# A change to a kernel

A Trainium2 kernel in raw Bass. Each change is traced through the code before it is run; then its result is given, and at the end why.

## The inputs

From the reference program:

~~~python
D_MODEL = 2048
BATCH = 1
SEQ = 256
DEPTH = 1
DEC_BATCH = 8
DEC_SEQ = 4
PAST_LEN = 2048
PAGE_SIZE = 128
N_HEADS = 16
HEAD_DIM = 64
ATTN_WIDTH = N_HEADS * HEAD_DIM
POOL_WIDTH = D_MODEL - ATTN_WIDTH
IN_WIDTH = 3 * ATTN_WIDTH + POOL_WIDTH
POOL_WINDOWS = (2, 4, 8, 16)
N_POOL_GROUPS = len(POOL_WINDOWS)
POOL_GROUP_WIDTH = POOL_WIDTH // N_POOL_GROUPS
POOL_BUF = max(POOL_WINDOWS) - 1
DILATED = ((128, 1), (512, 4), (2048, 16))
MAX_WINDOW = max(w for w, _ in DILATED)
QBLOCK = 128
NUM_BUCKETS = 32
MAX_DISTANCE = MAX_WINDOW
N_GROUPS = 4
EXPERTS_PER_GROUP = 4
N_EXPERTS = N_GROUPS * EXPERTS_PER_GROUP
TOP_K_INNER = 2
D_EXPERT = 512
EPS = 1e-6
SCALE = HEAD_DIM ** -0.5
NEG_INF = -1e30
kernel_name = 'hymba_pool_dilated_hmoe_step'
_drawn_inputs = setup_inputs
def setup_inputs(seed: int = 0) -> dict:
    key = jax.random.key(seed)
    ks = jax.random.split(key, 24)
    win_buf = min(MAX_WINDOW, PAST_LEN)
    nrm = jax.random.normal
    def w(k, shape, fan_in):
        return nrm(k, shape, jnp.float32) * fan_in ** -0.5
    return {
        'x_prompt': nrm(ks[0], (BATCH, SEQ, D_MODEL), jnp.float32),
        'x_sample': nrm(ks[1], (DEC_BATCH, DEC_SEQ, D_MODEL), jnp.float32),
        'cache_k': nrm(ks[2], (DEPTH, DEC_BATCH, win_buf, N_HEADS, HEAD_DIM), jnp.float32),
        'cache_v': nrm(ks[3], (DEPTH, DEC_BATCH, win_buf, N_HEADS, HEAD_DIM), jnp.float32),
        'state_pool': nrm(ks[4], (DEPTH, DEC_BATCH, POOL_BUF, POOL_WIDTH), jnp.float32),
        'rel_bias': 0.5 * nrm(ks[5], (NUM_BUCKETS, N_HEADS), jnp.float32),
        'ln1_w': 1.0 + 0.1 * nrm(ks[6], (DEPTH, D_MODEL), jnp.float32),
        'w_in': w(ks[7], (DEPTH, D_MODEL, IN_WIDTH), D_MODEL),
        'q_norm_w': 1.0 + 0.1 * nrm(ks[8], (DEPTH, HEAD_DIM), jnp.float32),
        'k_norm_w': 1.0 + 0.1 * nrm(ks[9], (DEPTH, HEAD_DIM), jnp.float32),
        'w_pool': w(ks[10], (DEPTH, N_POOL_GROUPS, POOL_GROUP_WIDTH, POOL_GROUP_WIDTH), POOL_GROUP_WIDTH),
        'pool_scale': 1.0 + 0.1 * nrm(ks[11], (DEPTH, POOL_WIDTH), jnp.float32),
        'w_o': w(ks[12], (DEPTH, D_MODEL, D_MODEL), D_MODEL),
        'ln2_w': 1.0 + 0.1 * nrm(ks[13], (DEPTH, D_MODEL), jnp.float32),
        'w_router_group': w(ks[14], (DEPTH, D_MODEL, N_GROUPS), D_MODEL),
        'b_router_group': 0.01 * nrm(ks[15], (DEPTH, N_GROUPS), jnp.float32),
        'w_router_expert': w(ks[16], (DEPTH, D_MODEL, N_EXPERTS), D_MODEL),
        'b_router_expert': 0.01 * nrm(ks[17], (DEPTH, N_EXPERTS), jnp.float32),
        'w_gate': w(ks[18], (DEPTH, N_EXPERTS, D_MODEL, D_EXPERT), D_MODEL),
        'w_up': w(ks[19], (DEPTH, N_EXPERTS, D_MODEL, D_EXPERT), D_MODEL),
        'w_down': w(ks[20], (DEPTH, N_EXPERTS, D_EXPERT, D_MODEL), D_EXPERT),
    }
def setup_inputs(seed=0):
    import zlib
    import numpy as np
    out = dict(_drawn_inputs(seed))
    spreads = {}
    factors = {'q_norm_w': 2.925, 'b_router_group': 64.0, 'b_router_expert': 9.675}
    for name, (base, spread) in spreads.items():
        noise = np.random.default_rng([zlib.crc32(name.encode()), seed]).standard_normal(out[name].shape)
        drawn = base * np.exp(spread * noise) if base else spread * noise
        out[name] = __import__('jax').numpy.asarray(drawn.astype(out[name].dtype))
    for name, factor in factors.items():
        out[name] = (out[name] * factor).astype(out[name].dtype)
    return out
~~~

## The kernel

This version passes the check below. Parts that the changes do not touch are left out, as marked.

~~~python
from contextlib import ExitStack
import math
import numpy as np
import concourse.bass as bass
from concourse import mybir
from concourse.alu_op_type import AluOpType as ALU
F32 = mybir.dt.float32
I32 = mybir.dt.int32
BF16 = mybir.dt.bfloat16
ACT = mybir.ActivationFunctionType
AX = mybir.AxisListType
P = 128
D = 2048
DC = D // P
# ... lines 15 to 17 left out
CHUNKS = [(0, 128), (128, 128), (256, 32)]
H, HD = 16, 64
PAIRS = H // 2
AW = H * HD
PW = D - AW
# ... lines 23 to 28 left out
EPS = 1e-6
# ... lines 30 to 56 left out
def shape_constants():
# ... lines 58 to 104 left out
    for k, (t0, n) in enumerate(CHUNKS):
# ... lines 106 to 112 left out
        self.eng, self.sem, self.n = eng, sem, 0
# ... lines 114 to 129 left out
def build(nc, a, o, ctx):
    def sb(name, shape, dt=F32):
        return ctx.enter_context(nc.sbuf_tensor(name, shape, dt))
    def sem(name):
        return ctx.enter_context(nc.semaphore(name))
    ring = sb("ring", [P, SLOTS, SLOT])
    HT = sb("HT", [P, DC * TOK])
    X = sb("X", [P, 3 * D])
# ... lines 138 to 145 left out
    stat = sb("stat", [P, 160])
    pidx = sb("pidx", [P, 64], I32)
    gates = sb("gates", [P, (NQ + 4) * GV])
    PS = ctx.enter_context(nc.psum_tensor("PS", [P, 8, TILE], F32))
    hT = HT[:, :].rearrange("p (c t) -> p c t", t=TOK)
    x_rows = X[:, :].rearrange("p (c d) -> p c d", d=D)
# ... lines 152 to 159 left out
    relP = small[0:33, 572:588]
    sq_tmp = X[:, 0:2048]
    near_k = X[:, 2048:3072]
    gS = SF[0:H, 0:3, :].rearrange("p a n -> p (a n)")
# ... lines 164 to 181 left out
    T = ring[:, 4, :].rearrange("p (h n) -> p h n", h=H)
    c_one = ring[0:33, 5, 0:384]
    c_pool = ring[:, 5, 0:1792]
    wpool = ring[:, 5, 1792:3840].rearrange("p (g c e) -> p g c e", g=4, c=2)
    x1T = X[:, 0:DC * TOK].rearrange("p (c t) -> p c t", t=TOK)
    route = X[:, 4608:4608 + 653]
    R = X[:, 5264:5264 + 460]
    LG = X[0:20, 5728:5728 + TOK]
    Pm = Z[:, 2048:3200].rearrange("p (c k n) -> p c k n", c=3, k=3)
    GT = gates[:, 0:(NQ + 2) * GV].rearrange("p (n v) -> p n v", v=GV)
    GS = [gates[:, (NQ + 2 + n) * GV:(NQ + 3 + n) * GV] for n in range(2)]
    XG = [X[:, n * D:(n + 1) * D] for n in range(2)]
    HTG = [v.rearrange("p (c t) -> p c t", t=4 * CAP) for v in (HT[:, 0:4096], Z[:, 4096:8192])]
    OUT = [Z[:, 8192 + 2048 * n:10240 + 2048 * n] for n in range(2)]
    SGT = [Z[:, 256 * n:256 * n + 256].rearrange("p (h t) -> p h t", t=P) for n in range(2)]
    SIL, HID = Z[:, 512:1024], Z[:, 1024:1536]
    HIDT = Z[:, 1536:2048].rearrange("p (f t) -> p f t", t=P)
    SR, SG = Z[:, 3200:3456], Z[:, 3456:3712]
    selb = [ranks[:, 2 * P + 12 + 16 * c:2 * P + 28 + 16 * c] for c in range(PASSES)]
    slot_no = route[:, 2 * P + 1:2 * P + 1 + CAP]
    g_scr = nc.dram_tensor("g_scr", (H, 384), F32).ap()
    q_scr = nc.dram_tensor("q_scr", (NS, AW), F32).ap()
    x1_scr = nc.dram_tensor("x1_scr", (TOK, D), F32).ap()
    landed = [sem(f"landed{s}") for s in range(SLOTS)]
    x_in = [sem(f"x_in{k}") for k in range(3)]
    const_in, state_in = sem("const_in"), sem("state_in")
    one_in, keys_in, T_in, pool_in = (sem(n) for n in ("one_in", "keys_in", "T_in", "pool_in"))
    g_stored, x_again, route_in, x1_stored = sem("g_stored"), sem("x_again"), sem("route_in"), sem("x1_stored")
    stored, pstored = sem("stored"), sem("pstored")
# ... lines 211 to 217 stand in the diff
    k_in, q_in = [sem(f"k_in{n}") for n in range(3)], [sem(f"q_in{n}") for n in range(2)]
    q_stored, near_in, k_used, q_zero = sem("q_stored"), sem("near_in"), sem("k_used"), sem("q_zero")
    sTq, sTk, sTq_moved, sTk_moved = (sem(n) for n in ("sTq", "sTk", "sTq_moved", "sTk_moved"))
    kt_turned, ktn, near_done, near_moved, new_done, new_moved = (
        sem(n) for n in ("kt_turned", "ktn", "near_done", "near_moved", "new_done", "new_moved"))
    scored, sm_in, sm_exp, sm_norm, sm_turned, ptn_moved, ptm_moved = (
        sem(n) for n in ("scored", "sm_in", "sm_exp", "sm_norm", "sm_turned", "ptn_moved", "ptm_moved"))
    v_in = [sem(f"v_in{n}") for n in range(2)]
    vn_in, o_zero, o_done, os_moved, sOT, ot_moved = (
        sem(n) for n in ("vn_in", "o_zero", "o_done", "os_moved", "sOT", "ot_moved"))
    d_done, d_moved, y_done, y_moved = (sem(n) for n in ("d_done", "d_moved", "y_done", "y_moved"))
    pT, qk_moved, pS, s_added, p_negmax, p_exp, p_inv, p_norm = (
        sem(n) for n in ("pT", "qk_moved", "pS", "s_added", "p_negmax", "p_exp", "p_inv", "p_norm"))
    pPT, ppt_moved, pO, po_moved = (sem(n) for n in ("pPT", "ppt_moved", "pO", "po_moved"))
    tables_in, down_part = sem("tables_in"), sem("down_part")
    wo_done, wo_moved = sem("wo_done"), sem("wo_moved")
    rl_done, rl_moved, lgT_done, expd = sem("rl_done"), sem("rl_moved"), sem("lgT_done"), sem("expd")
    exp_in, oh_ready, rank_done, pm_ready, idx_done, idx_ready, gates_ready = (
        sem(n) for n in ("exp_in", "oh_ready", "rank_done", "pm_ready", "idx_done", "idx_ready", "gates_ready"))
    idx_copied, pool_turn, rows_ready = sem("idx_copied"), sem("pool_turn"), sem("rows_ready")
    x1_turned, x1_moved = sem("x1_turned"), sem("x1_moved")
    gathered = [sem(f"gathered{n}") for n in range(2)]
    scattered = [sem(f"scattered{n}") for n in range(2)]
    htg_turned, htg_moved, gs_ready, y_init = (sem(n) for n in ("htg_turned", "htg_moved", "gs_ready", "y_init"))
    sr_ready, sgt_done, sgt_moved, sel_ready, erank_done, combined, out_moved = (
        sem(n) for n in ("sr_ready", "sgt_done", "sgt_moved", "sel_ready", "erank_done", "combined", "out_moved"))
    g0_used, u0_used, d0_used = sem("g0_used"), sem("u0_used"), sem("d0_used")
    gate_done, up_done, sil_ready, hid_ready = sem("gate_done"), sem("up_done"), sem("sil_ready"), sem("hid_ready")
    hidT_done, hidT_moved, down_done, out_rows = sem("hidT_done"), sem("hidT_moved"), sem("down_done"), sem("out_rows")
    w_in_t = a["w_in"][0].rearrange("(c p) n -> p c n", p=P)
    w_o_t = a["w_o"][0].rearrange("(c p) n -> p c n", p=P)
    xp_t = a["x_prompt"][0].rearrange("(c p) d -> p c d", p=P)
    xs_t = a["x_sample"].rearrange("b t d -> (b t) d")
    def load_columns(q, w_t, col, par):
        for half in range(2):
            s = 2 * par + half
            q.dma_start(ring[:, s, :].rearrange("p (c n) -> p c n", n=TILE),
                        w_t[:, half * 8:half * 8 + 8, col:col + TILE]).then_inc(landed[s], 16)
    def mid_rows(q, name, b, dst, done):
        q.dma_start(dst, a[name][0, b, PAST - 512:PAST - NEAR].rearrange("(s p) h d -> p s (h d)", p=P)).then_inc(done, 16)
    def far_rows(q, name, b, dst, done):
        src = a[name][0, b, 0:PAST - 512].rearrange("(s x j) h d -> x s j (h d)", j=16, x=32)
        for t in range(DEC_T):
            q.dma_start(dst[t:P:4, :, :], src[:, :, t, :]).then_inc(done, 16)
    def near_rows(q, name, b, dst, done):
# ... lines 263 to 268 stand in the diff
    BASE_WO = [4] * 4
    BASE_MOE = [n + 2 for n in BASE_WO] + [0, 0]
    @block.sync
    def _(sp):
        sp.dma_start(x_rows[:, 0, :], xp_t[:, 0, :]).then_inc(x_in[0], 16)
        sp.dma_start(x_rows[0:NS, 2, :], xs_t).then_inc(x_in[2], 16)
        sp.dma_start(x_rows[:, 1, :], xp_t[:, 1, :]).then_inc(x_in[1], 16)
        sp.dma_start(c_one, a["c_bias"]).then_inc(one_in, 16)
        for par in range(2):
            load_columns(sp, w_in_t, par * TILE, par)
        sp.dma_start(c_keys, a["c_keys"][:, 0:KCOLS]).then_inc(keys_in, 16)
        sp.dma_start(relB[32:41], a["c_keys"][32:41, KCOLS:KCOLS + P]).then_inc(keys_in, 16)
        sp.dma_start(relB[0:32].rearrange("p (b h) -> p b h", h=H),
                     a["small"][0:32, 572:588].unsqueeze(1).to_broadcast([32, DEC_B, H])).then_inc(keys_in, 16)
        def keys(n):
            (far_rows if n % 2 else mid_rows)(sp, "cache_k", n // 2, k_tile[n % 3], k_in[n % 3])
        def queries(b):
            for t in range(DEC_T):
                sp.dma_start(q_tile[b % 2][t:P:4, :],
                             q_scr[b * DEC_T + t:b * DEC_T + t + 1, :].to_broadcast([32, AW])).then_inc(q_in[b % 2], 16)
        keys(0)
# ... lines 290 to 295 stand in the diff
        queries(0)
        queries(1)
        for n in range(3, 2 * DEC_B):
            sp.wait_ge(k_used, n - 2)
            if n % 2 == 0 and n > 2:
                queries(n // 2)
            keys(n)
        sp.wait_ge(near_moved, DEC_B)
        sp.wait_ge(z_moved, 3 + 18)
        for t in range(DEC_T):
            sp.dma_start(v_new[32 * t:32 * t + 32, :], z[0:NS, 2, 2 * AW:3 * AW]).then_inc(vn_in, 16)
        def values(b):
            n = b % 2
            near_rows(sp, "cache_v", b, v_tile[n][:, 6, :], v_in[n])
            mid_rows(sp, "cache_v", b, v_tile[n][:, 0:3, :], v_in[n])
            far_rows(sp, "cache_v", b, v_tile[n][:, 3:6, :], v_in[n])
        sp.wait_ge(k_used, 2 * DEC_B - 1)
        sp.dma_start(state, a["state_pool"][0].rearrange("b r n -> (b r) n")).then_inc(state_in, 16)
        sp.wait_ge(k_used, 2 * DEC_B)
        sp.dma_start(c_pool, a["c_pool"]).then_inc(pool_in, 16)
        sp.dma_start(wpool, a["w_pool"][0].rearrange("g (c p) e -> p g c e", p=P)).then_inc(pool_in, 16)
        sp.wait_ge(g_stored, 16)
        sp.dma_start(T, bass.AP(g_scr.tensor, 0, [[1, P], [384, H], [1, 256]])).then_inc(T_in, 16)
        sp.wait_ge(proj_done, 28)
        values(0)
        sp.wait_ge(proj_done, 32)
        values(1)
        for b in range(2, DEC_B):
            sp.wait_ge(o_done, b - 1)
# ... lines 325 to 333 left out
        sp.dma_start(z[:, 0:2, 0:D], xp_t).then_inc(x_again, 16)
        sp.dma_start(z[0:NS, 2, 0:D], xs_t).then_inc(x_again, 16)
# ... lines 336 to 343 left out
        def experts(it, par8):
# ... lines 345 to 351 left out
            def rows(s, w, half):
                for e in range(2):
                    sp.dma_start(ring[:, s + e, :].rearrange("p (f n) -> p f n", n=D),
# ... lines 355 to 381 left out
    def _(pool):
# ... lines 383 to 386 left out
        for n, name in ((1, "k"), (2, "v")):
            if n == 2:
                pool.wait_ge(z_moved, 3 + 18)
# ... lines 390 to 393 left out
        pool.wait_ge(z_moved, 3 + 24)
# ... lines 395 to 408 left out
        def scatter(n, added):
            to = bass.IndirectOffsetOnAxis(ap=pidx[:, 54 + 2 * n:55 + 2 * n], axis=0)
            if added:
                return pool.indirect_dma_start(out=o["y"], out_offset=to, in_=XG[n], in_offset=None,
                                               compute_op=ALU.add)
# ... lines 414 to 432 left out
            stage_rows(n, 0, n, n + 1)
            gather(n)
        pool.wait_ge(y_init, 32)
        pool.wait_ge(idx_ready, 1)
        experts(0)
        experts(1, last=True)
        pool.wait_ge(gathered[0], 16 * 3)
        most = pool.value_load(pidx[0:1, 52:53], min_val=0, max_val=2 * TOK)
        with pool.If(most > P):
            gather(1)
            pool.wait_ge(rows_ready, PASSES)
            with pool.Fori(1, 2 * PASSES) as c:
                with pool.Fori(0, 2) as j:
                    experts(c * 2 + j, added=True)
            for n in range(2):
                pool.wait_ge(gathered[n], 16 * (4 * PASSES + 1))
    @block.scalar
    def _(act):
        act.dma_start(eye2[:, :], a["c_eye"]).then_inc(const_in, 16)
        act.dma_start(small[:, 0:588], a["small"]).then_inc(const_in, 16)
        act.sem_inc(zT_moved, 2)
        act.sem_inc(zT_turned, 2)
        act.wait_ge(root_in, 1)
        act.activation(stat[:, 114:115], stat[:, 3:4], ACT.Square).then_inc(tables_in, 1)
        for k in (0, 2, 1):
            m = CHUNKS[k][1]
            act.wait_ge(x_in[k], 16)
            act.activation(Z[0:m, k * D:(k + 1) * D], x_rows[0:m, k, 0:D], ACT.Square,
# ... lines 461 to 468 stand in the diff
        act.dma_start(g_scr, gS).then_inc(g_stored, 16)
        def block_out(i, q, done, turn0):
            act.wait_ge(done, 8 * i + (q + 1))
            act.wait_ge(zT_turned, 8 * i + (8 * turn0 + q + 1))
            act.activation(zTs[:, q % 2, :], PS[:, q % 2, 0:TOK], ACT.Copy).then_inc(zT_moved, 1)
        def head_roots(w):
            for part in range(2):
                act.wait_ge(root_in, 3 + 2 * w + part)
                v = stat[:, 16:48] if part else stat[0:NS, 48:64]
                act.activation(v, v, ACT.Sqrt).then_inc(roots, 1)
        def near_turned(b):
            for g in range(2):
                act.wait_ge(kt_turned, 2 * b + g + 1)
                act.activation(KT[:, g * TILE:(g + 1) * TILE], PS[:, 6 + g, :], ACT.Copy).then_inc(ktn, 1)
            if b + 1 < DEC_B:
                near_rows(act, "cache_k", b + 1, near_k, near_in)
        def near_scores(b):
            if b == 0:
                act.wait_ge(g_stored, 16)
            act.wait_ge(near_done, b + 1)
# ... lines 489 to 494 stand in the diff
            if q in (3, 7) and i < 3:
                load_columns(act, w_in_t, (2 * i + 2 + q // 7) * TILE, q // 7)
            if q in (4, 7):
                par = q // 7
# ... lines 499 to 505 stand in the diff
                act.wait_ge(sTq, 1)
                act.wait_ge(q_zero, 1)
                for e in range(2):
                    r = slice(64 * e, 64 * e + 64)
                    act.activation(Qall[r].rearrange("p a (b e t) -> p (a b) e t", e=2, t=4)[:, :, e, :],
                                   PS[r, 6, 0:256].rearrange("p (x t) -> p x t", t=4), ACT.Copy).then_inc(sTq_moved, 1)
            if g >= 11 and g % 2 and g < 27:
                near_turned((g - 11) // 2)
            if g >= 12 and g % 2 == 0 and g < 28:
                near_scores((g - 12) // 2)
            if g == 21:
                head_roots(1)
                act.wait_ge(const_in, 32)
                act.activation(stat[:, 112:113], eye[:, 0:1], ACT.Exp).then_inc(tables_in, 1)
            if g == 25:
                act.wait_ge(sTk, 1)
                act.activation(kTn, PS[:, 5, 256:512].rearrange("p (a t) -> p a t", t=NS), ACT.Copy).then_inc(sTk_moved, 1)
            if g == 27:
                act.wait_ge(new_done, 1)
                act.activation(SF[:, 7, :].rearrange("p (b a e) -> p b a e", a=PAIRS, e=2),
                               PS[:, 5, 128:256].rearrange("p (a b e) -> p b a e", b=DEC_B, e=2),
                               ACT.Copy).then_inc(new_moved, 1)
            if g == 29:
                act.wait_ge(tables_in, 2)
                act.wait_ge(sm_in, 4)
                act.activation(Pf, Pf, ACT.Exp).then_inc(sm_exp, 1)
        act.wait_ge(sm_turned, 1)
        act.activation(PTn.rearrange("p b (h t) -> p t b h", t=4),
                       PS[:, 5, :].rearrange("p (t b h) -> p t b h", t=4, h=H), ACT.Copy).then_inc(ptn_moved, 1)
        def heads_turned(i):
            act.wait_ge(pT, i + 1)
            act.activation(qT, PS[:, 6, 0:256], ACT.Copy, scale=SCALE).then_inc(qk_moved, 1)
            act.activation(kT, PS[:, 6, 256:512], ACT.Copy).then_inc(qk_moved, 1)
        def pool_out(k):
            act.wait_ge(y_done, k + 1)
            act.activation(hT[:, 8 + k, :], PS[:, 7, 0:TOK], ACT.Identity, scale=pscale[:, k:k + 1]).then_inc(y_moved, 1)
        heads_turned(0)
        for i in range(PAIRS):
# ... lines 544 to 546 left out
            act.activation(dT[i // 2 % 2][:, i % 2, :], PS[:, 7, 0:TOK], ACT.Copy).then_inc(d_moved, 1)
            act.wait_ge(p_negmax, i + 1)
            for par in range(2):
                for q, (c0, c1) in enumerate(((0, 128), (128, 384))):
                    n = 2 * par + q
                    act.activation(PP[:, par, c0:c1], PP[:, par, c0:c1], ACT.Exp, bias=stat[:, 68 + n:69 + n],
                                   accum_out=stat[:, 76 + n:77 + n]).then_inc(p_exp, 1)
# ... lines 554 to 557 left out
            act.activation(OS, PS[:, 4, 0:256], ACT.Copy).then_inc(os_moved, 1)
            act.wait_ge(pPT, i + 1)
            act.activation(PPT, PS[:, 0:2, 0:384], ACT.Copy).then_inc(ppt_moved, 1)
# ... lines 561 to 563 left out
            act.activation(hT[:, i, 0:SEQ], PS[:, 4, 256:512], ACT.Copy).then_inc(po_moved, 1)
        for k in range(6, 8):
            pool_out(k)
        act.wait_ge(root_in, 7)
        for n in range(4 * 4 + 3):
            if n < 16:
                block_out(n // 8, n % 8, wo_done, 4)
            if n % 4 == 2 and n > 4:
                t = n // 4 - 1
                act.wait_ge(wo_moved, 3 * t + 6)
                for k, (t0, m) in enumerate(CHUNKS):
                    act.activation(z[0:m, k, D + t * TILE:D + (t + 1) * TILE], z[0:m, k, t * TILE:(t + 1) * TILE],
                                   ACT.Square, accum_out=stat[0:m, 96 + 4 * k + t:97 + 4 * k + t]).then_inc(squares, 1)
# ... lines 577 to 580 left out
        act.dma_start(o["y"][0:SEQ, :].rearrange("(c p) d -> p c d", p=P), z[:, 0:2, 0:D]).then_inc(y_init, 16)
        act.dma_start(o["y"][SEQ:TOK, :], z[0:NS, 2, 0:D]).then_inc(y_init, 16)
        act.wait_ge(const_in, 32)
        act.activation(stat[:, 113:114], eye[:, 0:1], ACT.Sqrt).then_inc(tables_in, 1)
        act.wait_ge(root_in, 8)
        act.activation(stat[:, 4:7], stat[:, 4:7], ACT.Sqrt).then_inc(roots, 1)
        act.wait_ge(rl_done, 1)
        act.activation(LG, PS[0:20, 5, 0:TOK], ACT.Copy).then_inc(rl_moved, 1)
# ... lines 589 to 592 left out
        def prepared(n, nth):
            act.wait_ge(sgt_done, nth)
            act.activation(SGT[n], PS[:, 7, 0:256].rearrange("p (h t) -> p h t", t=P), ACT.Copy).then_inc(sgt_moved, 1)
        def experts(it):
            for k in range(4):
                if k % 2:
                    prepared(1 - k // 2, it * 2 + (k // 2 + 2))
                act.wait_ge(gate_done, it * 4 + (k + 1))
                act.activation(SIL, PS[:, 0, :], ACT.Silu).then_inc(sil_ready, 1)
                act.wait_ge(hidT_done, it * 4 + (k + 1))
                act.activation(HIDT, PS[:, 2, :].rearrange("p (f t) -> p f t", t=P), ACT.Copy).then_inc(hidT_moved, 1)
                for q in range(4):
                    if q < 3:
                        act.wait_ge(down_part, it * 12 + (3 * k + q + 1))
                    else:
                        act.wait_ge(down_done, it * 4 + (k + 2))
                    act.activation(OUT[k % 2][:, q * TILE:(q + 1) * TILE], PS[:, 3 + q, :], ACT.Copy).then_inc(out_moved, 1)
        act.wait_ge(x1_stored, 16 * 8)
        act.wait_ge(y_init, 32)
        prepared(0, 1)
        with act.Fori(0, 2) as it:
            experts(it)
        act.wait_ge(idx_ready, 1)
        most = act.value_load(pidx[0:1, 52:53], min_val=0, max_val=2 * TOK)
        with act.If(most > P):
            with act.Fori(1, 2 * PASSES) as c:
                with act.Fori(0, 2) as j:
                    experts(c * 2 + j)
    @block.tensor
    def _(pe):
        def mm(out, lhsT, rhs, start, stop):
            return pe.matmul(out, lhsT, rhs, start=start, stop=stop, skip_group_check=True)
# ... lines 625 to 637 stand in the diff
                c = 4 * g + q
# ... lines 639 to 644 stand in the diff
                pe.wait_ge(zT_moved, 8 * i + (8 * turn0 + q + 3))
                if q % 4 == 0:
                    pe.wait_ge(moved, 6 * i + (3 * (q // 4) + 3))
                for k, (t0, m) in enumerate(CHUNKS):
                    ins = pe.transpose(PS[0:m, 2 + k, (q % 4) * P:(q % 4 + 1) * P], zTs[:, q % 2, t0:t0 + m], eye)
                ins.then_inc(zT_turned, 1)
            pe.wait_ge(zT_moved, 8 * i + (8 * turn0 + q + 1))
            for half in range(2):
                s = 2 * (q // 4) + half
                if q % 4 == 0:
                    pe.wait_ge(landed[s], 16 * i + 16 * (base[s] + 1))
                w = ring[:, s, :].rearrange("p (c n) -> p c n", n=TILE)
                for c in range(8):
                    cc = half * 8 + c
                    ins = mm(PS[:, q % 2, 0:TOK], w[:, c, (q % 4) * P:(q % 4 + 1) * P], hT[:, cc, :],
                             cc == 0, cc == DC - 1)
            ins.then_inc(done, 1)
            if q:
                turn_block(q - 1)
            if q == 7:
                turn_block(7)
        def turn_queries():
            pe.wait_ge(normed, 1)
            for pair in range(PAIRS):
                ins = pe.transpose(PS[:, 6, pair * NS:(pair + 1) * NS], z[0:NS, 2, pair * P:(pair + 1) * P],
                                   eye[0:NS, 0:NS])
            ins.then_inc(sTq, 1)
        def turn_near(b):
            pe.wait_ge(near_in, 16 * (b + 1))
# ... lines 674 to 682 left out
        def near_products(b):
# ... lines 684 to 688 left out
            for pair in range(PAIRS):
                ins = mm(PS[:, 5, pair * 8:pair * 8 + 8], KT[:, pair * P:(pair + 1) * P],
# ... lines 691 to 699 left out
        def new_products():
            pe.wait_ge(near_moved, DEC_B)
            for pair in range(PAIRS):
                for t in range(4):
                    ins = mm(PS[32 * t:32 * t + 32, 5, 128 + pair * H:128 + (pair + 1) * H], kTn[:, pair, :],
                             Qall[:, pair, :].rearrange("p (x t) -> p x t", t=4)[:, :, t], True, True)
            ins.then_inc(new_done, 1)
        def all_scores():
# ... lines 708 to 711 left out
            for n in range(3):
                s0, s1 = 4 * n, min(4 * n + 4, NKEY)
                mm(PS[:, 5 + n, 0:(s1 - s0) * P], relB, c_keys[:, s0 * P:s1 * P], True, False)
                for s in range(s0, s1):
                    ins = mm(PS[:, 5 + n, (s - s0) * P:(s - s0 + 1) * P], SF[:, s, :], eye, False, True)
# ... lines 717 to 723 left out
        for g in range(32):
            column_block(g // 8, g % 8, proj_done, z_moved, [0] * 4, 0)
# ... lines 726 to 739 left out
        def turn_heads(i):
            if i:
                pe.wait_ge(qk_moved, 2 * i)
            for c in range(2):
                mm(PS[:, 6, c * P:(c + 1) * P], z[:, c, i * P:(i + 1) * P], flip, True, True)
# ... lines 745 to 747 left out
        def head_scores(i):
# ... lines 749 to 751 left out
            for c, (k0, k1) in enumerate(((0, 128), (128, 384))):
                for par in range(2):
                    r = slice(64 * par, 64 * par + 64)
                    ins = mm(PS[:, 2 + par, k0:k1], qT[r, c * P:(c + 1) * P], kT[r, 0:k1 - k0], True, True)
            ins.then_inc(pS, 1)
        def windows(i):
# ... lines 758 to 764 left out
            mm(bank[:, 0:256], z[:, 0, u0:u0 + P], c_pool[:, g * 256:(g + 1) * 256], True, False)
            mm(bank[:, 128:256], z[:, 1, u0:u0 + P], c_pool[:, 1024 + g * 128:1152 + g * 128], False, True)
            mm(bank[:, 256:288], state[:, g * GW + ch * P:g * GW + (ch + 1) * P],
               c_pool[0:DEC_B * BUF, 1536 + g * 32:1568 + g * 32], False, False)
            mm(bank[:, 256:288], z[0:NS, 2, u0:u0 + P],
               c_pool[0:NS, 1664 + g * 32:1696 + g * 32], False, True).then_inc(d_done, 1)
        def group_map(k):
# ... lines 772 to 775 left out
            for ch in range(2):
                ins = mm(PS[:, 7, 0:TOK], wpool[:, g, ch, eh * P:(eh + 1) * P], dT[g % 2][:, ch, :], ch == 0, ch == 1)
            ins.then_inc(y_done, 1)
        def outputs(b, slots):
            for s in slots:
                probs = PTn[:, b, :] if s == 6 else v_probs(s, b)
                values = v_new if s == 7 else v_tile[b % 2][:, s, :]
                for j in range(4):
                    ins = mm(PS[32 * j:32 * j + H, 4, 0:256], probs[:, j * H:(j + 1) * H],
# ... lines 785 to 788 left out
        pe.wait_ge(z_moved, 3 + 24)
# ... lines 790 to 794 left out
        for i in range(PAIRS):
# ... lines 796 to 814 left out
            for par in range(2):
                for n in range(3):
                    ins = mm(PS[:, par, n * P:(n + 1) * P], PP[:, par, n * P:(n + 1) * P], flip, True, True)
# ... lines 818 to 827 left out
            for par in range(2):
                v0 = 2 * AW + i * P + 64 * par
                mm(PS[64 * par:64 * par + 64, 4, 256:512], z[:, 0, v0:v0 + 64], PPT[:, par, 0:256], True, False)
                ins = mm(PS[64 * par:64 * par + 64, 4, 384:512], z[:, 1, v0:v0 + 64], PPT[:, par, 256:384], False, True)
# ... lines 832 to 837 left out
        def x1_block(c):
# ... lines 839 to 841 left out
            for k, (t0, m) in enumerate(CHUNKS):
                ins = pe.transpose(PS[:, 6 + c % 2, t0:t0 + m], z[0:m, k, c * P:(c + 1) * P], eye[0:m, 0:m])
            ins.then_inc(x1_turned, 1)
        def router_block(c):
            pe.wait_ge(x1_moved, c + 1)
            ins = mm(PS[0:20, 5, 0:TOK], wr[:, c, :], x1T[:, c, :], c == 0, c == DC - 1)
# ... lines 848 to 857 left out
        for k, (t0, m) in enumerate(CHUNKS):
# ... lines 859 to 863 left out
        for n, parts in enumerate((((tri, 0),), ((ones, 0), (tri, 1)), ((ones, 0), (ones, 1), (tri, 2)),
                                   ((ones, 0), (ones, 1), (ones, 2)))):
            for q, (m, k) in enumerate(parts):
                ins = mm(PS[:, 7, 4 * n:4 * n + 4], m, oh[k], q == 0, q == len(parts) - 1)
        ins.then_inc(rank_done, 1)
        def pass_table(c, bank, at, col0, n_col):
            for k in range(3):
                ins = mm(PS[:, bank, at + n_col * c:at + n_col * (c + 1)], Pm[:, c, k, :],
                         R[:, col0 + n_col * k:col0 + n_col * (k + 1)], k == 0, k == 2)
            ins.then_inc(idx_done, 1)
        def expert_ranks(c, ready):
            pe.wait_ge(sel_ready, ready)
            ins = mm(PS[:, 3, 128 + 16 * c:144 + 16 * c], tri, selb[c], True, True)
            if c == 0:
                ins = mm(PS[:, 3, 176:192], ones, selb[c], True, True)
# ... lines 879 to 884 left out
        def select(n, j, bank):
            for i in range(2):
                c = 2 * j + i
                ins = mm(PS[:, bank, 256 * i:256 * i + 256], XG[n][:, c * P:(c + 1) * P], SR, True, True)
# ... lines 889 to 893 left out
        def experts(it):
            def up(k, bank, s, w_half, nth, done):
# ... lines 896 to 898 left out
                for c in range(8):
                    cc = w_half * 8 + c
                    for e in range(2):
                        col = (2 * (k % 2) + e) * CAP
                        ins = mm(PS[64 * e:64 * e + 64, bank, :], HTG[k // 2][:, cc, col:col + CAP], w[e][:, c, :],
# ... lines 904 to 910 left out
            def down(k, half):
# ... lines 912 to 918 left out
                w = [ring[:, s + e, :].rearrange("p (f n) -> p f n", n=D) for e in range(2)]
                for g in range(8):
                    f, q = (g % 2, g // 2) if half else (g // 4, g % 4)
                    ff = half * 2 + f
                    for e in range(2):
                        ins = mm(PS[64 * e:64 * e + 64, 3 + q, :], HIDT[:, ff, 64 * e:64 * e + 64],
# ... lines 925 to 936 left out
            def combine(n):
                pe.wait_ge(sgt_moved, it * 2 + (n + 1))
                for q in range(4):
# ... lines 940 to 944 left out
                    for h in range(2):
                        ins = mm(PS[:, 7 if q % 2 else 2, :], SGT[n][:, h, :], OUT[h][:, q * TILE:(q + 1) * TILE],
# ... lines 947 to 978 left out
        pe.wait_ge(gathered[0], 16)
        pe.wait_ge(sr_ready, 1)
        for j in range(8):
            if j >= 4:
                pe.wait_ge(htg_moved, j - 3)
            select(0, j, FIRST_BANKS[j % 4])
        pe.wait_ge(gates_ready, 1)
        pass_table(0, 4, 128, 232, 16)
        pe.wait_ge(gates_ready, 2)
        pe.wait_ge(htg_moved, 5)
        turn_gates()
        with pe.Fori(0, 2) as it:
            experts(it)
        pe.wait_ge(idx_ready, 1)
        most = pe.value_load(pidx[0:1, 52:53], min_val=0, max_val=2 * TOK)
        with pe.If(most > P):
            for c in range(1, PASSES):
                pe.wait_ge(pm_ready, 3 * c + 3)
                pass_table(c, 4, 64, 292, 12)
                pass_table(c, 3, 64, 364, 16)
                pass_table(c, 4, 128, 232, 16)
                expert_ranks(c, c + 2)
            with pe.Fori(1, 2 * PASSES) as c:
                with pe.Fori(0, 2) as j:
                    experts(c * 2 + j)
    @block.vector
    def _(dve):
        steps = Steps(dve, dve_step)
# ... lines 1007 to 1029 stand in the diff
            m, k0, k1, s0 = PARTS[part]
            nk = k1 - k0
            v = z[0:m, k0:k1, w * AW:(w + 1) * AW]
            tmp = sq_tmp[0:m, 0:nk * AW]
            sums = stat[0:m, s0:s0 + nk * H]
            did(dve.tensor_tensor(tmp.rearrange("p (c n) -> p c n", n=AW), v, v, ALU.mult))
            settle()
            did(dve.tensor_reduce(sums, tmp.rearrange("p (s d) -> p s d", d=HD), AX.X, ALU.add))
            settle()
            dve.tensor_scalar(sums, sums, 1.0 / HD, EPS, ALU.mult, ALU.add).then_inc(root_in, 1)
        def head_norm(w, part):
            m, k0, k1, s0 = PARTS[part]
            nk = k1 - k0
            v4 = z[0:m, k0:k1, w * AW:(w + 1) * AW].rearrange("p c (h d) -> p c h d", d=HD)
            sums = stat[0:m, s0:s0 + nk * H]
            wide = qkw[0:m, w, :].unsqueeze(1).unsqueeze(1).to_broadcast([m, nk, H, HD])
            dve.wait_ge(roots, 2 + 2 * w + part)
            did(dve.reciprocal(sums, sums))
            settle()
            if w == 0 and part == 0:
                did(dve.tensor_scalar(sums, sums, SCALE, None, ALU.mult))
                settle()
            did(dve.tensor_tensor(v4, v4, sums.rearrange("p (c h) -> p c h", h=H).unsqueeze(3).to_broadcast(
                [m, nk, H, HD]), ALU.mult))
            settle()
            dve.tensor_tensor(v4, v4, wide, ALU.mult).then_inc(normed, 1)
        def step(ins):
            did(ins)
            settle()
        def scores(n):
# ... lines 1060 to 1063 left out
            step(dve.tensor_tensor(tile, tile, q_tile[b % 2].unsqueeze(1).to_broadcast([P, SLOT3, AW]), ALU.mult))
            s0 = 8 if n % 2 else 4
            dve.tensor_reduce(SF[:, s0:s0 + SLOT3, b * H:(b + 1) * H], tile.rearrange("p s (h d) -> p s h d", d=HD),
                              AX.X, ALU.add).then_inc(k_used, 1)
        dve.wait_ge(z_moved, 3 + 6)
# ... lines 1069 to 1072 left out
        for n in range(2 * DEC_B):
            if n == 8:
                dve.wait_ge(z_moved, 3 + 12)
# ... lines 1076 to 1084 left out
        part4 = stat[:, 116:132].rearrange("p (t n) -> p t n", n=4)
        most4 = stat[:, 132:136]
# ... lines 1087 to 1099 left out
        for n in range(4):
            did(dve.tensor_reduce(part4[:, :, n], by_step(Pf, n), AX.X, ALU.add))
        settle()
        step(dve.tensor_reduce(most4, part4, AX.X, ALU.add))
        step(dve.reciprocal(most4, most4))
        for n in range(4):
            dve.tensor_tensor(by_step(Pf, n), by_step(Pf, n), wide4(n), ALU.mult).then_inc(sm_norm, 1)
        for n, (bank, c0, s0, ns, own) in enumerate(((6, 0, 0, 3, own4), (6, 384, 3, 1, own32), (7, 0, 4, 3, own4))):
            dve.wait_ge(sm_turned, bank - 4)
            dve.tensor_tensor(PTm[:, s0:s0 + ns, :, :].rearrange("p s b (h t) -> p (s b h) t", t=4),
                              PS[:, bank, c0:c0 + ns * P].unsqueeze(2).to_broadcast([P, ns * P, 4]),
                              own.unsqueeze(1).to_broadcast([P, ns * P, 4]), ALU.mult).then_inc(ptm_moved, 1)
        dve.wait_ge(z_moved, 3 + 24)
        dve.memset(PS[:, 4, 0:256], 0.0).then_inc(o_zero, 1)
        dve.wait_ge(T_in, 16)
        for i in range(PAIRS):
            dve.wait_ge(pS, i + 1)
            for c0, c1, t0 in ((0, 128, 128), (128, 384, 0)):
                dve.tensor_tensor(PP[:, :, c0:c1], PS[:, 2:4, c0:c1], T[:, 2 * i:2 * i + 2, t0:t0 + c1 - c0],
                                  ALU.add).then_inc(s_added, 1)
            dve.wait_ge(s_added, 2 * i + 2)
            for q, (c0, c1) in enumerate(((0, 128), (128, 384))):
                did(dve.tensor_reduce(stat[:, 84 + q:87 + q:2], PP[:, :, c0:c1], AX.X, ALU.max))
            settle()
            dve.tensor_scalar(stat[:, 68:72], stat[:, 84:88], -1.0, None, ALU.mult).then_inc(p_negmax, 1)
            dve.wait_ge(p_exp, 4 * i + 4)
            dve.reciprocal(stat[:, 88:92], stat[:, 76:80]).then_inc(p_inv, 1)
            dve.wait_ge(p_inv, i + 1)
            for q, (c0, c1) in enumerate(((0, 128), (128, 384))):
                dve.tensor_tensor(PP[:, :, c0:c1], PP[:, :, c0:c1],
                                  stat[:, 88 + q:91 + q:2].unsqueeze(2).to_broadcast([P, 2, c1 - c0]),
                                  ALU.mult).then_inc(p_norm, 1)
# ... lines 1132 to 1141 left out
        dve.memset(stat[:, 96:108], 1.0).then_inc(root_in, 1)
# ... lines 1143 to 1145 left out
        for n in range(DC + 5):
            if n in (4, 8, 12, 16):
                t = n // 4 - 1
                dve.wait_ge(zT_turned, 32 + 4 * t + 6)
                for k, (t0, m) in enumerate(CHUNKS):
                    xt = z[0:m, k, t * TILE:(t + 1) * TILE]
                    dve.tensor_tensor(xt, PS[0:m, 2 + k, :], xt, ALU.add).then_inc(wo_moved, 1)
            if n >= 5:
                c = n - 5
                dve.wait_ge(x1_turned, c + 1)
                dve.tensor_scalar(x1T[:, c, :], PS[:, 6 + c % 2, 0:TOK], ln2T[:, c:c + 1], None,
                                  ALU.mult).then_inc(x1_moved, 1)
        dve.wait_ge(squares, 3 + 12)
        did(dve.tensor_reduce(stat[:, 0:3], stat[:, 96:108].rearrange("p (k t) -> p k t", t=4), AX.X, ALU.add))
        settle()
        dve.tensor_scalar(stat[:, 4:7], stat[:, 0:3], 1.0 / D, EPS, ALU.mult, ALU.add).then_inc(root_in, 1)
        step(dve.memset(R, 0.0))
        dve.wait_ge(roots, 6)
        step(dve.reciprocal(stat[:, 8:11], stat[:, 4:7]))
# ... lines 1165 to 1168 left out
        for k, (t0, m) in enumerate(CHUNKS):
            did(dve.scalar_tensor_tensor(L[0:m, k, :], PS[0:m, 6, 20 * k:20 * k + 20], stat[0:m, 8 + k:9 + k],
                                         rb[0:m], ALU.mult, ALU.add))
# ... lines 1172 to 1181 left out
        def first_of(dst, src, most):
            step(dve.tensor_tensor(dst, src, wide(most), ALU.is_equal))
            step(dve.tensor_tensor(dst, dst, order, ALU.mult))
# ... lines 1185 to 1188 left out
        dve.tensor_tensor(oh, oh, valid.to_broadcast([P, 3, 4]), ALU.mult).then_inc(oh_ready, 1)
# ... lines 1190 to 1195 left out
        did(dve.tensor_tensor(rh[:, :, 0:4], oh, tokens.to_broadcast([P, 3, 4]), ALU.mult))
        did(dve.tensor_copy(rh[:, :, 4:8], oh))
        did(dve.tensor_tensor(rh[:, :, 8:12], oh, wide(stat[:, 8:11].unsqueeze(2)), ALU.mult))
        dve.wait_ge(rank_done, 1)
        step(dve.tensor_tensor(rank, PS[:, 7, 0:12].rearrange("p (k n) -> p k n", n=4), oh, ALU.mult))
        did(dve.tensor_reduce(R[:, 224:225], PS[:, 7, 12:16], AX.X, ALU.max))
        step(dve.tensor_reduce(pos, rank, AX.X, ALU.add))
# ... lines 1203 to 1208 left out
        def rows_of(c):
            got, miss = R[:, 328 + 12 * c:340 + 12 * c], R[:, 208 + 4 * c:212 + 4 * c]
            step(dve.tensor_copy(got, PS[:, 4 if c else 6, 64 + 12 * c:76 + 12 * c]))
            step(dve.tensor_scalar(miss, got[:, 4:8], -1.0, 1.0, ALU.mult, ALU.add))
            step(dve.tensor_scalar(miss, miss, spare[:, 0:1], None, ALU.mult))
            step(dve.tensor_tensor(miss, miss, got[:, 0:4], ALU.add))
# ... lines 1215 to 1221 left out
        def ranks_of(c):
            ahead = GT[:, 8 * c:8 * c + 4, 5:9]
            step(dve.scalar_tensor_tensor(ahead, PS[:, 3, 128 + 16 * c:144 + 16 * c].rearrange("p (g v) -> p g v", v=4),
                                          1.0, selb[c].rearrange("p (g v) -> p g v", v=4), ALU.add, ALU.mult))
            did(dve.tensor_scalar(GT[:, 8 * c + 4:8 * c + 8, 5:9], ahead, -1.0 * CAP, None, ALU.add))
# ... lines 1227 to 1236 left out
        step(dve.tensor_tensor(leg, le[:, :, 0:4], wide(oh[:, :, 0:1]), ALU.mult))
        for g in range(1, 4):
            step(dve.tensor_tensor(work, le[:, :, 4 * g:4 * g + 4], wide(oh[:, :, g:g + 1]), ALU.mult))
            step(dve.tensor_tensor(leg, leg, work, ALU.add))
        step(dve.tensor_reduce(m1, leg, AX.X, ALU.max))
        first_of(top, leg, m1)
        step(dve.tensor_scalar(work, top, NEG, None, ALU.mult))
        step(dve.tensor_tensor(leg, leg, work, ALU.add))
# ... lines 1245 to 1247 left out
        step(dve.tensor_tensor(leg, top, work, ALU.add))
        rs = R[:, 364:412].rearrange("p (k g v) -> p k g v", g=NG, v=4)
        for g in range(NG):
            did(dve.tensor_tensor(rs[:, :, g, :], leg, wide(oh[:, :, g:g + 1]), ALU.mult))
        settle()
        dve.memset(stat[:, 111:112], 0.0).then_inc(sel_ready, 1)
# ... lines 1254 to 1259 left out
        for v in range(4):
            ins = dve.tensor_scalar(SR[:, CAP * v:CAP * (v + 1)], slot_no, GT[:, 0, 5 + v:6 + v], GT[:, 0, 4:5],
                                    ALU.is_equal, ALU.mult)
# ... lines 1263 to 1265 left out
        def pair_out(n, j, bank):
            dve.tensor_tensor(HTG[n][:, 2 * j:2 * j + 2, :], PS[:, bank, :].rearrange("p (c t) -> p c t", c=2),
                              ln2T[:, 2 * j:2 * j + 2].unsqueeze(2).to_broadcast([P, 2, 4 * CAP]),
                              ALU.mult).then_inc(htg_moved, 1)
        dve.wait_ge(expd, 2)
        step(dve.tensor_reduce(m1, expg, AX.X, ALU.add))
        step(dve.tensor_scalar(tmp3, ge, 1.0, None, ALU.add))
        step(dve.tensor_tensor(m1, m1, tmp3, ALU.mult))
        step(dve.reciprocal(m1, m1))
        step(dve.tensor_tensor(m2, m1, ge, ALU.mult))
        step(dve.tensor_tensor(gate4, top, wide(m1), ALU.mult))
        step(dve.tensor_tensor(work, work, wide(m2), ALU.mult))
        step(dve.tensor_tensor(gate4, gate4, work, ALU.add))
        rg = R[:, 232:280].rearrange("p (k g v) -> p k g v", g=NG, v=4)
        for g in range(NG):
            did(dve.tensor_tensor(rg[:, :, g, :], gate4, wide(oh[:, :, g:g + 1]), ALU.mult))
        settle()
        dve.memset(stat[:, 110:111], 0.0).then_inc(gates_ready, 1)
# ... lines 1284 to 1288 left out
        for v in range(4):
            did(dve.tensor_scalar(SG[:, CAP * v:CAP * (v + 1)], slot_no, GT[:, 0, 5 + v:6 + v], GT[:, 0, v:v + 1],
                                  ALU.is_equal, ALU.mult))
        settle()
        dve.memset(stat[:, 110:111], 0.0).then_inc(gates_ready, 1)
        dve.sem_inc(out_rows, 4)
        step(dve.tensor_scalar(R[:, 225:226], R[:, 225:226], 1.0 * P / CAP, None, ALU.mult))
# ... lines 1296 to 1300 left out
        def experts(it, added=False):
            def places(n):
                dve.tensor_copy(GS[1 - n].unsqueeze(1), GT[:, bass.ds(it * 2 + (n + 1), 1), :]).then_inc(gs_ready, 1)
                dve.wait_ge(gs_ready, it * 2 + (n + 1))
                for v in range(4):
                    dve.tensor_scalar(SR[:, CAP * v:CAP * (v + 1)], slot_no, GS[1 - n][:, 5 + v:6 + v],
                                      GS[1 - n][:, 4:5], ALU.is_equal, ALU.mult)
                    ins = dve.tensor_scalar(SG[:, CAP * v:CAP * (v + 1)], slot_no, GS[1 - n][:, 5 + v:6 + v],
                                            GS[1 - n][:, v:v + 1], ALU.is_equal, ALU.mult)
# ... lines 1310 to 1313 left out
            def hidden(k):
                dve.wait_ge(sil_ready, it * 4 + (k + 1))
                dve.wait_ge(up_done, it * 4 + (k + 2))
                dve.tensor_tensor(HID, SIL, PS[:, 1, :], ALU.mult).then_inc(hid_ready, 1)
            def rows_out(n):
                for q in range(4):
# ... lines 1320 to 1323 left out
                    else:
                        dve.tensor_tensor(v, PS[:, 7 if q % 2 else 2, :], v, ALU.add).then_inc(out_rows, 1)
# ... lines 1326 to 1350 left out
_OUTS = [("y", (TOK + P, D)), ("k_prompt", (1, 1, SEQ, H, HD)), ("v_prompt", (1, 1, SEQ, H, HD)),
         ("pool_prompt", (1, 1, BUF, PW)), ("k_sample", (1, DEC_B, DEC_T, H, HD)),
         ("v_sample", (1, DEC_B, DEC_T, H, HD)), ("pool_sample", (1, DEC_B, BUF, PW))]
# ... lines 1354 to 1370 left out
def kernel(**inputs):
# ... lines 1372 to 1389 left out
    return (y[0:SEQ].reshape(1, SEQ, D), y[SEQ:TOK].reshape(DEC_B, DEC_T, D),
            r["out_k_prompt"], r["out_v_prompt"], r["out_pool_prompt"],
            r["out_k_sample"], r["out_v_sample"], r["out_pool_sample"])
~~~

## The check

Each version is built for the chip and then run in the instruction-level simulator with its race detector on. The run must end, and the outputs must be finite and agree with the reference within bounds. A version can fail by a data race, a semaphore race, a deadlock, NaN or inf, wrong values, a read of memory that it has not written, or a refusal by the build. The simulator fills memory that was never written with NaN and refuses most reads of bytes that still belong to an earlier tile. The race detector takes semaphore waits and drains, with what follows from them, as order. Queue order serves between TensorE's matmuls and transposes, except in the row-tile case below; on another engine it does not order a compute instruction's write after an earlier compute instruction's read, whatever the distance. It also counts as data races, when nothing orders them, two engines on one PSUM bank and 32-partition quadrant, reads included; two matmuls from different row tiles of one tiling mode into one bank and quadrant; and two Pool instructions in which different Q7 cores both read or both write the same 16 partitions, the cores being counted from each operand's start partition. A wait on an engine's compute instruction covers its earlier compute instructions. Most reads of SBUF or PSUM bytes last written under another tensor's name are refused, padding included.

## Change 1, to the kernel above

~~~diff
--- before.py
+++ after.py
@@ -211,7 +211,7 @@
     dve_step, act_step = sem("dve_step"), sem("act_step")
     squares, root_in, roots = sem("squares"), sem("root_in"), sem("roots")
     h_turned, h_moved = sem("h_turned"), sem("h_moved")
-    rms_ready, h_rows = sem("rms_ready"), [sem(f"h_rows{k}") for k in range(3)]
+    rms_ready = sem("rms_ready")
     bias_mm, g_ready = sem("bias_mm"), sem("g_ready")
     proj_done, z_moved, zT_moved, zT_turned = (sem(n) for n in ("proj_done", "z_moved", "zT_moved", "zT_turned"))
     normed = sem("normed")
@@ -263,6 +263,7 @@
         q.dma_start(dst, a[name][0, b, PAST - NEAR:PAST].rearrange("p h d -> p (h d)")).then_inc(done, 16)
     def k_landed(n):
         return sum(64 if m % 2 else 16 for m in range(n % 3, n + 1, 3))
+    ORDER = (0, 2, 1)
     TURN_BANKS = (6, 7, 0, 1)
     FIRST_BANKS = (7, 0, 1, 2)
     block = ctx.enter_context(nc.Block())
@@ -290,6 +291,7 @@
         sp.wait_ge(bias_mm, 1)
         keys(1)
         sp.wait_ge(h_turned, 12)
+        sp.wait_ge(squares, 3)
         near_rows(sp, "cache_k", 0, near_k, near_in)
         keys(2)
         sp.wait_ge(q_stored, 16)
@@ -461,8 +463,6 @@
                            accum_out=stat[0:m, k:k + 1]).then_inc(squares, 1)
         act.wait_ge(root_in, 2)
         act.activation(stat[:, 4:7], stat[:, 4:7], ACT.Sqrt).then_inc(roots, 1)
-        act.wait_ge(rms_ready, 1)
-        act.activation(x_rows[:, 1, :], x_rows[:, 1, :], ACT.Identity, scale=stat[:, 9:10]).then_inc(h_rows[1], 1)
         act.wait_ge(bias_mm, 1)
         act.activation(gS, PS[0:H, 5, 0:384], ACT.Copy).then_inc(g_ready, 1)
         act.wait_ge(g_ready, 1)
@@ -489,6 +489,7 @@
             act.activation(SF[:, 0:4, b * H:(b + 1) * H], PS[:, 5, 0:64].rearrange("p (h t) -> p t h", t=4),
                            ACT.Copy).then_inc(near_moved, 1)
         act.sem_inc(z_moved, 3)
+        act.wait_ge(rms_ready, 1)
         for g in range(32):
             i, q = g // 8, g % 8
             block_out(i, q, proj_done, 0)
@@ -499,7 +500,7 @@
                 act.wait_ge(zT_turned, 8 * i + (4 * par + 6))
                 for k, (t0, m) in enumerate(CHUNKS):
                     act.activation(z[0:m, k, (2 * i + par) * TILE:(2 * i + par + 1) * TILE],
-                                   PS[0:m, 2 + k, :], ACT.Copy).then_inc(z_moved, 1)
+                                   PS[0:m, 2 + k, :], ACT.Identity, scale=stat[0:m, 8 + k:9 + k]).then_inc(z_moved, 1)
             if g == 8:
                 head_roots(0)
             if g == 10:
@@ -625,13 +626,11 @@
         for s in (up_done, d0_used, down_done):
             pe.sem_inc(s, 1)
         pe.wait_ge(const_in, 32)
-        pe.wait_ge(one_in, 16)
-        mm(PS[0:H, 5, 0:384], relP, c_one, True, True).then_inc(bias_mm, 1)
         for n in range(12):
-            k, g = n // 4, n % 4
+            k, g = ORDER[n // 4], n % 4
             m = CHUNKS[k][1]
             if g == 0:
-                pe.wait_ge(h_rows[k], 1)
+                pe.wait_ge(x_in[k], 16)
             if n >= 4:
                 pe.wait_ge(h_moved, n - 3)
             for q in range(4):
@@ -639,6 +638,8 @@
                 ins = pe.transpose(PS[:, TURN_BANKS[n % 4], q * m:(q + 1) * m], x_rows[0:m, k, c * P:(c + 1) * P],
                                    eye[0:m, 0:m])
             ins.then_inc(h_turned, 1)
+        pe.wait_ge(one_in, 16)
+        mm(PS[0:H, 5, 0:384], relP, c_one, True, True).then_inc(bias_mm, 1)
         pe.wait_ge(h_moved, 12)
         def column_block(i, q, done, moved, base, turn0):
             def turn_block(q):
@@ -1007,23 +1008,18 @@
         did, settle = steps.did, steps.settle
         dve.sem_inc(wo_moved, 3)
         dve.memset(stat[:, 0:4], 1.0).then_inc(root_in, 1)
-        dve.wait_ge(squares, 3)
-        dve.tensor_scalar(stat[:, 4:7], stat[:, 0:3], 1.0 / D, EPS, ALU.mult, ALU.add).then_inc(root_in, 1)
-        dve.wait_ge(roots, 1)
-        dve.reciprocal(stat[:, 8:11], stat[:, 4:7]).then_inc(rms_ready, 1)
-        dve.wait_ge(rms_ready, 1)
-        for k in (0, 2):
-            m = CHUNKS[k][1]
-            dve.tensor_scalar(x_rows[0:m, k, :], x_rows[0:m, k, :], stat[0:m, 8 + k:9 + k], None,
-                              ALU.mult).then_inc(h_rows[k], 1)
         for n in range(12):
-            k, g = n // 4, n % 4
+            k, g = ORDER[n // 4], n % 4
             t0, m = CHUNKS[k]
             dve.wait_ge(h_turned, n + 1)
             dve.tensor_tensor(hT[:, 4 * g:4 * g + 4, t0:t0 + m],
                               PS[:, TURN_BANKS[n % 4], 0:4 * m].rearrange("p (c t) -> p c t", c=4),
                               ln1T[:, 4 * g:4 * g + 4].unsqueeze(2).to_broadcast([P, 4, m]),
                               ALU.mult).then_inc(h_moved, 1)
+        dve.wait_ge(squares, 3)
+        dve.tensor_scalar(stat[:, 4:7], stat[:, 0:3], 1.0 / D, EPS, ALU.mult, ALU.add).then_inc(root_in, 1)
+        dve.wait_ge(roots, 1)
+        dve.reciprocal(stat[:, 8:11], stat[:, 4:7]).then_inc(rms_ready, 1)
         dve.memset(Qall, 0.0).then_inc(q_zero, 1)
         PARTS = ((NS, 2, 3, 48), (P, 0, 2, 16))
         def head_squares(w, part):
~~~

### Trace

1. Hunks, in order.
- Semaphores: `h_rows` goes, `rms_ready` stays.
- `ORDER = (0, 2, 1)` is added.
- Sync gains `wait_ge(squares, 3)` before the load into `near_k`.
- Scalar loses its scaling of `x_rows[:, 1, :]` and the `rms_ready` wait before it.
- Scalar gains `wait_ge(rms_ready, 1)` before the 32 column blocks.
- The `z` evacuation becomes Identity with `scale=stat[0:m, 8 + k:9 + k]`, reading banks 2 to 4.
- Tensor: the bias product into bank 5 moves behind the 12 transposes, the chunk order changes, and `x_in[k]` replaces `h_rows[k]`.
- Vector: the row scaling goes, `hT` is filled first, and the `stat[:, 4:7]` and `stat[:, 8:11]` work moves behind it.

2. Algebra. Before, `hT` held x·r·ln1, with r one number per token. Now it holds x·ln1. The product contracts over features only, so r can be applied afterwards if it is still applied per token. `column_block` makes feature-by-token results in `PS[:, q % 2, 0:TOK]`, Scalar copies them to `zTs`, and the transpose writes `PS[0:m, 2 + k, ...]` with tokens on partitions. The factor `stat[0:m, 8+k]` is one value per partition for chunk k: tokens 0–127 take column 8, 128–255 column 9, and 256–287 column 10, rows 0 to 31. The orientation is right.

3. Does every consumer of the projection see the factor? `z` columns (2i+par)·512 with i = 0..3 and par = 0..1 cover 0 to 4095, the whole of IN_WIDTH. All eight tiles go through the changed line. Head squares, the value rows and the pooling all read `z`. The output projection uses `wo_moved` and a Vector add of the reloaded x, so no factor belongs there. The head norm's EPS is added to squares of scaled `z`, as before.

4. Chunk order. Tensor and Vector both use `k, g = ORDER[n // 4], n % 4`. n=0: k=0, g=0, bank 6. n=4: k=2, m=32, bank 6, columns 0:128, destination `hT[:, 0:4, 256:288]`. n=8: k=1, bank 6, destination 128:256. n=11: bank 1, g=3. The two sides agree, and all 16 feature chunks by 288 tokens are filled.

5. Bank reuse: at n=4 Tensor waits `h_moved` 1, which is the end of Vector's n=0 read of bank 6. At n=8 it waits 5, the n=4 read. At n=11 it waits 8, the n=7 read of bank 1. Each bank is handed over only after a Vector read that itself waited for the earlier transpose. No two row tiles meet in a bank.

6. Bias product. It writes bank 5 after n=11, while Vector may still read banks 6, 7, 0 and 1, so the banks differ. Its operands `relP` and `c_one` are covered by `const_in` 32 and `one_in` 16. Could later bank 5 work overtake Scalar's copy to `gS`? Column block 0's turn needs `zT_moved` at least 3, and Scalar makes that increment after `act.wait_ge(g_ready, 1)`. Any later near product comes after that wait on Tensor's queue, so the copy has finished.

7. First reads of x. Tensor reads `x_rows[0:m, k]` after `x_in[k]` reaches 16, which one DMA per semaphore supplies. For k=2 only rows 0:32 are loaded and only those are read. Vector needs `ln1T`. If it sits in `small`, Tensor's `const_in` wait precedes `h_turned` 1, on which Vector waits.

8. Overwrites of X. `near_k` is columns 2048:3072, within chunk 1. Its readers are now Tensor's transposes and Scalar's Square. Formerly the scaling chain implied that the squares had ended, but transposes no longer imply it. The sync wait `squares` 3 covers the reader and `h_turned` 12 covers Tensor. `keys(2)` follows both waits on the same queue. `keys(1)` waits `bias_mm`, now later still. The location of `k_tile` is not printed; if it lies in X from column 3072 up, third-buffer loads start behind both waits.

9. `sq_tmp` is chunk 0. Vector writes it in `head_squares`, after its own `h_turned` 12 and `squares` 3 waits. Both readers are done. `Qall`'s memset also keeps both waits in front of it.

10. Squares scratch against `z`. Scalar writes squares to Z columns 0:6144 and later writes `z`. Same-engine overwriting needs an order beyond the queue if the detector asks for one. Scalar waits `root_in` 2, which Vector posts after `squares` 3, so the order is there.

11. `stat`. Vector's memset of 0:4 gives `root_in` 1. Scalar waits for it, then accumulates columns 0, 2 and 1, and unused rows stay 1.0. Vector waits `squares` 3 and writes 4:7, posting `root_in` 2. Scalar takes roots in place and posts `roots` 1. Vector waits, writes 8:11 and posts `rms_ready` 1. Scalar's added wait stands before g=0, ahead of the first scaled evacuation at g=4. The only printed rewrite of 8:11 is in the router part, behind Vector's `z_moved` 3+24 = 27, which equals 3 plus 8·3 evacuations. Both directions close.

12. Does removing Vector's `rms_ready` wait expose anything? It guarded Vector's own read of 8:11 in the deleted scaling. The next printed read by Vector comes after the rewrite in the router part. Nothing in between on Vector uses those columns in printed lines.

13. Deadlock question, since Vector now posts `root_in` 2 late. Vector waits for Tensor's 12 transposes, which need only DMAs and `h_moved`. Scalar's DMAs for `eye2` and `small` are issued before any wait. The squares need `root_in` 1 and `x_in`. Then come `root_in` 2, `roots` 1 and `rms_ready`. Tensor's bias product needs `one_in`, issued before sync's `bias_mm` wait. Sync waits `bias_mm`, `h_turned` and `squares` in turn, none of which needs a later sync DMA: the first two column loads are already issued. Scalar waits `bias_mm`, then `rms_ready`. No cycle appears.

14. Counts. `root_in` is still 1, 2, then 3 and up for head squares; `roots` is 1, then `2 + 2 * w + part`. `squares` comes from Scalar alone, and the added threshold 3 is met by the third Square. `h_rows` has no printed user left.

15. Legality: Scalar reads fp32 PSUM and writes fp32 SBUF with a `[m, 1]` scale in SBUF, all from partition 0. The Trainium skill's page on ScalarE activation LUTs allows a per-partition pointer scale, and the deleted line used Identity in the same form. Identity is a simple function; the load is placed by the compiler in any case.

16. Forecast: no fault is found. The riskiest new access is the near-key load over chunk 1 while Scalar may still square it, closed by `sp.wait_ge(squares, 3)`. Second is Scalar's read of `stat[0:m, 8 + k]`, closed by `act.wait_ge(rms_ready, 1)`. What remains is the unseen placement of `k_tile`, `Qall` and `c_keys`. The version is expected to pass.

Verdict before the run: it passes the check (chance of passing: 91 in 100).

### Result

The version passed the check.

## Why change 1 passed

A near version failed with a data race:

~~~text
RaceCondition: Single-core race (core 0)
WRITE(X) without proper synchronization with prior op READ(X) which is Activation instruction #6, but this WRITE is only synchronized with Activation instructions through #0. The current op is SDMA packets on HWDGE queue of SP (qSPDynamicHW) engines 0,1,2,3,4,5,6,7,8,9,10,11,12,13,14,15 (#16 on engine 0).
Prior Instruction I-839 : ACT Activation wait:S[x_in1]>=16 out=[dt.float32@Z_set+2048:[[12288, 128], [1, 2048]], dt.float32@stat_set+1:[[160, 128], [1, 1]]] in=[dt.float32@X_set+2048:[[6144, 128], [1, 2048]], 0, 1, 0] func=ActivationFunctionType.Square  update:S[squares]++1
[cut]
~~~

From that version to this one:

~~~diff
--- before.py
+++ after.py
@@ -292,4 +292,5 @@
         keys(1)
         sp.wait_ge(h_turned, 12)
+        sp.wait_ge(squares, 3)
         near_rows(sp, "cache_k", 0, near_k, near_in)
         keys(2)
~~~

The place most likely to break is `near_k = X[:, 2048:3072]`, inside chunk 1, which Scalar's last Square (k=1) reads. Before the change, squaring was ordered ahead of the transposes: Vector's `dve.wait_ge(squares, 3)` led to `rms_ready`, then to `h_rows`, on which Tensor waited. So `h_turned` 12 implied the Squares. Now Tensor waits only `x_in[k]` and Vector fills `hT` before its `squares` wait. `h_turned` 12 therefore proves only that Tensor's reads ended. The added `sp.wait_ge(squares, 3)` covers Scalar's reads.

The near version lacks only that line. Its message names a write of X from the SP queue against the Square that reads `X_set+2048` after `x_in1`, with Activation order known only through #0. It does not name the load; the one-line difference makes `near_rows(sp, "cache_k", 0, near_k, near_in)` the likely writer. The rule, from the checker and the code, is that a DMA write needs semaphore waits or drains, with what follows from them, to order it after every earlier compute instruction's read.

Scalar's reads of `stat[0:m, 8 + k:9 + k]` are closed by `act.wait_ge(rms_ready, 1)`, and the per-token factor commutes with the feature contraction. No run of a version without that wait is shown.

On a chip. No chip run of this version is shown, and a pass in the simulator leaves that open.

The trace in hindsight. Step 8 decided it: it saw that transposes no longer imply the Squares and closed `near_k` with the sync wait. The near version's message confirms that hazard. Steps 1 and 13 miscount: "the 12 transposes" and "Tensor's 12 transposes" are 12 groups of 4, so 48 transposes with 12 increments of `h_turned`; the waits counted from them stand. The pass settles, for the simulator, the doubts about where `k_tile`, `Qall` and `c_keys` lie, left open in step 16. Step 8 on `k_tile` rested on left-out lines, and step 7 on `ln1T` assumed it "sits in `small`", also unseen. The algebra of steps 2 and 3 agrees with the passing values.

To carry over. When a change takes a computation out of the chain before a semaphore, list every engine that read the buffer about to be overwritten by a DMA, and check that the issuing queue is still ordered by waits or drains after each of them.
